# A change to a kernel

A Trainium2 kernel in raw Bass. Each change is traced through the code before it is run; then its result is given, and at the end why.

## The inputs

From the reference program:

~~~python
D_MODEL = 1024
BATCH = 1
SEQ = 256
DEPTH = 2
ATTN_HEAD_DIM = 64
ATTN_HEADS = D_MODEL // (2 * ATTN_HEAD_DIM)
ATTN_WIDTH = ATTN_HEADS * 2 * ATTN_HEAD_DIM
Q_BLOCK = 128
NUM_BUCKETS = 32
MAX_EXACT = NUM_BUCKETS // 2
MAX_DISTANCE = 128
SSD_D_INNER = 2 * D_MODEL
SSD_HEAD_DIM = 64
SSD_HEADS = SSD_D_INNER // SSD_HEAD_DIM
SSD_GROUPS = 4
SSD_D_STATE = 128
SSD_CONV = 4
SSD_CHUNK = 128
SSD_CONV_DIM = SSD_D_INNER + 2 * SSD_GROUPS * SSD_D_STATE
SSD_IN_DIM = 2 * SSD_D_INNER + 2 * SSD_GROUPS * SSD_D_STATE + SSD_HEADS
FFN_DIM = D_MODEL * 7 // 2
N_EXPERTS = 8
TOP_K = 2
NORM_EPS = 1e-6
kernel_name = "hybrid_diffattn_ssd_moe"
_drawn_inputs = setup_inputs
def setup_inputs(seed: int = 0) -> dict:
    key = jax.random.key(seed)
    ks = iter(jax.random.split(key, 40))
    n_even = (DEPTH + 1) // 2
    n_odd = DEPTH // 2
    def nrm(shape, scale):
        return jax.random.normal(next(ks), shape, jnp.float32) * scale
    def gain(shape):
        return 1.0 + nrm(shape, 0.02)
    dt0 = jnp.exp(jax.random.uniform(next(ks), (n_odd, SSD_HEADS), jnp.float32)
                  * (math.log(0.1) - math.log(0.001)) + math.log(0.001))
    dt_bias = dt0 + jnp.log(-jnp.expm1(-dt0))
    a_log = jnp.log(jax.random.uniform(next(ks), (n_odd, SSD_HEADS), jnp.float32, minval=1.0, maxval=16.0))
    return {
        "x": nrm((BATCH, SEQ, D_MODEL), 1.0),
        "rel_bias": nrm((NUM_BUCKETS, ATTN_HEADS), 0.5),
        "norm_mix": gain((DEPTH, D_MODEL)),
        "norm_ffn": gain((DEPTH, D_MODEL)),
        "attn_w_in": nrm((n_even, D_MODEL, 3 * ATTN_WIDTH), D_MODEL ** -0.5),
        "attn_q_gain": gain((n_even, ATTN_HEAD_DIM)),
        "attn_k_gain": gain((n_even, ATTN_HEAD_DIM)),
        "attn_lambda": nrm((n_even, 4, ATTN_HEAD_DIM), 0.1),
        "attn_subln": gain((n_even, 2 * ATTN_HEAD_DIM)),
        "attn_w_out": nrm((n_even, ATTN_WIDTH, D_MODEL), ATTN_WIDTH ** -0.5),
        "ffn_w_gate": nrm((n_even, D_MODEL, FFN_DIM), D_MODEL ** -0.5),
        "ffn_w_up": nrm((n_even, D_MODEL, FFN_DIM), D_MODEL ** -0.5),
        "ffn_w_down": nrm((n_even, FFN_DIM, D_MODEL), FFN_DIM ** -0.5),
        "ssd_w_in": nrm((n_odd, D_MODEL, SSD_IN_DIM), D_MODEL ** -0.5),
        "ssd_conv_w": nrm((n_odd, SSD_CONV, SSD_CONV_DIM), SSD_CONV ** -0.5),
        "ssd_conv_b": nrm((n_odd, SSD_CONV_DIM), 0.02),
        "ssd_dt_bias": dt_bias,
        "ssd_a_log": a_log,
        "ssd_d": gain((n_odd, SSD_HEADS)),
        "ssd_norm": gain((n_odd, SSD_D_INNER)),
        "ssd_w_out": nrm((n_odd, SSD_D_INNER, D_MODEL), SSD_D_INNER ** -0.5),
        "moe_router": nrm((n_odd, D_MODEL, N_EXPERTS), D_MODEL ** -0.5),
        "moe_w_gate": nrm((n_odd, N_EXPERTS, D_MODEL, FFN_DIM), D_MODEL ** -0.5),
        "moe_w_up": nrm((n_odd, N_EXPERTS, D_MODEL, FFN_DIM), D_MODEL ** -0.5),
        "moe_w_down": nrm((n_odd, N_EXPERTS, FFN_DIM, D_MODEL), FFN_DIM ** -0.5),
    }
def setup_inputs(seed=0):
    import zlib
    import numpy as np
    out = dict(_drawn_inputs(seed))
    spreads = {}
    factors = {}
    for name, (base, spread) in spreads.items():
        noise = np.random.default_rng([zlib.crc32(name.encode()), seed]).standard_normal(out[name].shape)
        drawn = base * np.exp(spread * noise) if base else spread * noise
        out[name] = __import__('jax').numpy.asarray(drawn.astype(out[name].dtype))
    for name, factor in factors.items():
        out[name] = (out[name] * factor).astype(out[name].dtype)
    return out
~~~

## The kernel

This version passes the check below. Parts that the changes do not touch are left out, as marked.

~~~python
import math
from contextlib import ExitStack
import numpy as np
import concourse.bass as bass
from concourse import mybir
F32 = mybir.dt.float32
F32R = mybir.dt.float32r
I32 = mybir.dt.int32
ALU = mybir.AluOpType
ACT = mybir.ActivationFunctionType
AX_X = mybir.AxisListType.X
P = 128
D = 1024
KD = D // P
T = 256
# ... lines 16 to 46 left out
NORM_MIX, NORM_FFN, CONV_B, SSD_NORM, SUBLN, Q_GAIN, K_GAIN = 0, 16, 32, 56, 72, 73, 74
# ... lines 48 to 83 left out
def conv_block(i):
    return 16 + 2 * i if i < 4 else 2 * i - 8
class Chain:
    def __init__(self, eng, sem):
        self.eng, self.sem, self.n = eng, sem, 0
# ... lines 89 to 92 left out
class Banks:
# ... lines 94 to 97 left out
    def plan(self, name, bank, tile=None):
        self.at[name] = (bank, self.count[bank], self.fulls[bank], tile)
        self.count[bank] += 1
        self.fulls[bank] += tile is None
    def claim(self, pe, name):
        b, k = self.at[name][:2]
        if k:
            pe.wait_ge(self.free[b], k)
    def finish(self, ins, name):
        assert self.at[name][3] is None
        ins.then_inc(self.full[self.at[name][0]], 1)
# ... lines 109 to 114 left out
    def release(self, ins, name):
        ins.then_inc(self.free[self.at[name][0]], 1)
    def released(self, eng, name):
        b, k = self.at[name][:2]
        eng.wait_ge(self.free[b], k + 1)
# ... lines 120 to 155 left out
def hybrid_trunk(nc, x, rel_bias, norm_mix, norm_ffn, attn_w_in, attn_q_gain, attn_k_gain, attn_lambda,
# ... lines 157 to 166 left out
    with ExitStack() as ctx:
        def sb(name, shape, dt=F32):
            return ctx.enter_context(nc.sbuf_tensor(name, shape, dt))
        def sem(name):
            return ctx.enter_context(nc.semaphore(name))
        cst = sb("cst", [P, NCONST])
        colA = sb("colA", [P, 96])
        colB = sb("colB", [P, 80])
# ... lines 175 to 197 left out
        mem = sb("mem", [P, SLOT_AT + RING * SLOT])
# ... lines 199 to 222 left out
        (xsT, BT, CT, xd, cbm, mix, cvb, wdt, dtv, dta, da, acs, alog, rg) = carve(
            [(16, T), (4, T), (4, T), (2, 2 * 512), (2, T + P), (HPG, T + P), (2, 512), (KD, SH), (TT, SH), (TT, SH),
             (TT, 2 * SH), (TT, SH), (2, SH), (2, T)], *LAYER)
        zr = slot_mem(3).rearrange("p (b t) -> p b t", b=16)
        xr = slot_mem(3)[:, 2048:4096].rearrange("p (b n) -> p b n", b=4)
# ... lines 228 to 257 left out
        def C(name, n=P):
            a, b = CONSTS[name]
            return cst[0:n, a:b]
        bank = [ctx.enter_context(nc.psum_tensor(f"bank{b}", [P, 512], F32)) for b in range(8)]
# ... lines 262 to 267 left out
        B = Banks(full, free, dense_tile_end)
        DENSE_NORM = {("attn_out", 1): 1, ("ffn_down", NC_F - 1): 2}
        CONV_TILES = [("ssd_b", 0), ("ssd_c", 0)] + [("ssd_x", t) for t in range(4)]
        CORE_AT = {("ssd_x", 3): 0, ("ssd_z", 0): 1, ("ssd_z", 1): 2, ("ssd_z", 2): 3}
        B.plan("mix", 2)
        for i in range(4):
            B.plan(("x", i), 4 + i)
        B.plan("rowsB", 4), B.plan("rowsA", 5), B.plan("dcol", 6), B.plan("ubias", 7)
        B.plan(("ms", 0), 6)
        for at in range(28):
            if at in QK_MEAN_AT:
                for hf in range(2):
                    B.plan(("qk_ms", 2 * QK_MEAN_AT[at] + hf), QK_MEAN_BANK[QK_MEAN_AT[at]] + hf)
            if at in SCORES_AT:
                for m in range(2):
                    B.plan(("s", SCORES_AT[at], m), 4 + m)
            if at in TURN_AT:
                B.plan(("at", TURN_AT[at]), 6)
            if at in VALUES_AT:
                B.plan(("o", VALUES_AT[at]), VALUES_BANK[VALUES_AT[at]])
            if at in O_MEAN_AT:
                B.plan(("o_ms", O_MEAN_AT[at]), O_MEAN_BANK[O_MEAN_AT[at]])
            if at % 4 == 0 and at < 24:
                t = at // 4
                for hf in range(2):
                    if t < 4:
                        B.plan(("qk", 2 * t + hf), 2 * (t % 2) + hf, ("attn_k" if t % 2 else "attn_q", t // 2))
                    else:
                        B.plan(("v", 2 * t - 8 + hf), 2 * (t % 2) + hf, ("attn_v", t - 4))
        for b in range(4):
            B.plan(("attn_acc", b), b, ("attn_out", 1) if b == 3 else None)
        B.plan(("ms", 1), 0)
        for c in range(NC_F):
            for hf in range(2):
                B.plan(("g", c, hf), 4 + hf, ("ffn_gate", c)), B.plan(("u", c, hf), 6 + hf, ("ffn_up", c))
        for b in range(4):
            B.plan(("ffn_acc", b), b, ("ffn_down", NC_F - 1) if b == 3 else None)
        B.plan(("ms", 2), 0), B.plan("dt", 1), B.plan("acs", 2)
# ... lines 306 to 313 stand in the diff
                else:
                    B.plan(("conv", 10 + hf), CORE_BANKS[g][hf], CONV_TILES[5])
# ... lines 316 to 328 stand in the diff
            B.plan(("ssd_acc", b), b, ("ssd_out", 3) if b == 3 else None)
        XNAT_BANK = {0: 5, 2: 6, 1: 7, 3: 0}
        B.plan("logits", 4)
        for i, b in XNAT_BANK.items():
            B.plan(("xnat", i), b)
        B.plan("rank", 2), B.plan("list0", 7)
        dense_uses = list(B.count)
        J = Banks(full, free, None)
        for c in range(NC_F):
            J.plan(("g", c), c % 2), J.plan(("hidT", c), 6)
        J.plan(("gather", 0), 1), J.plan(("gather", 1), 3)
        J.plan("list", 7)
# ... lines 341 to 384 left out
        qk_sq, qk_rstd = sem("qk_sq"), sem("qk_rstd")
        lam_dot, lam_exp, lam_ready = sem("lam_dot"), sem("lam_exp"), sem("lam_ready")
        logit_ready, p_ready, attn_ready = sem("logit_ready"), sem("p_ready"), sem("attn_ready")
# ... lines 388 to 394 stand in the diff
        place_ready = sem("place_ready")
        list_ready, this_ready = sem("list_ready"), sem("this_ready")
        in_h_rows, in_hrow = sem("in_h_rows"), sem("in_hrow")
# ... lines 398 to 408 left out
        SOURCE = {
# ... lines 410 to 413 left out
            "ssd_z": lambda t: cols(W_IN, 512 * t), "ssd_x": lambda t: cols(W_IN, DI + 512 * t),
# ... lines 415 to 433 left out
        def _(sp):
# ... lines 435 to 440 left out
            for src, part, r0, c0 in (
                    (norm_ffn.rearrange("i (b p) -> (i b) p", p=P), 1, NORM_FFN, 0),
                    (ssd_conv_b[0].rearrange("(b p) -> b p", p=P), 1, CONV_B, 0),
# ... lines 444 to 461 left out
            def job_tiles(e, job, first):
                for m, (kind, c) in enumerate(ET):
# ... lines 464 to 466 left out
                    elif slot == 3:
                        B.ready(sp, ("y_ms", GROUPS - 1))
# ... lines 469 to 483 left out
        def _(pool):
            B.released(pool, "ubias")
# ... lines 486 to 489 left out
            B.released(pool, ("attn_acc", 3))
# ... lines 491 to 496 left out
            nc.gpsimd.tensor_tensor(wdt[:, :, :], wdt[:, :, :],
                                    colB[:, NORM_MIX + KD:NORM_MIX + 2 * KD].unsqueeze(2).broadcast_to([P, KD, SH]),
                                    ALU.mult).then_inc(wdt_ready, 1)
            pool.wait_ge(in_router, 16)
            nc.gpsimd.tensor_tensor(router[:, :, :], router[:, :, :],
                                    colB[:, NORM_FFN + KD:NORM_FFN + 2 * KD].unsqueeze(2).broadcast_to([P, KD, E]),
                                    ALU.mult).then_inc(router_ready, 1)
            for c in range(NC_F):
                for hf in range(2):
                    pool.wait_ge(gate_silu_done, 2 * c + hf + 1)
# ... lines 507 to 512 stand in the diff
            pool.wait_ge(token_rate, 1)
            pool.dma_start(gain_row, norm_ffn[1:2, :].broadcast_to([P, D])).then_inc(in_gain_row, 16)
            pool.wait_ge(rows_ready, 4)
# ... lines 516 to 518 left out
            def add_rows(job):
# ... lines 520 to 522 left out
                pool.indirect_dma_start(out[0], bass.IndirectOffsetOnAxis(this_token, 0), ynat[0:SLOTS, :], None,
                                        compute_op=ALU.add).then_inc(summed, 16)
# ... lines 525 to 548 left out
        def _(pe):
            def mm(o, lhsT, rhs, start, stop, shared=False):
                return nc.tensor.matmul(o, lhsT, rhs, start=start, stop=stop, skip_group_check=shared)
# ... lines 552 to 567 left out
            B.finish(nc.tensor.transpose(bank[2][:, 0:16], rows[0:16, 1, :], cst[0:16, 0:16]), "mix")
            pe.wait_ge(in_x, 16)
            for i in range(4):
                B.claim(pe, ("x", i))
                for j in range(2):
                    for tt in range(TT):
                        last = nc.tensor.transpose(bank[4 + i][:, j * T + tt * P:j * T + (tt + 1) * P],
                                                   xin[:, tt, (2 * i + j) * P:(2 * i + j + 1) * P], C("ident"))
                B.finish(last, ("x", i))
            def mean_of_sum(n):
                b = B.at["ms", n][0]
                B.claim(pe, ("ms", n))
                pe.wait_ge(in_const, 16)
                pe.wait_ge(sum_ready, n + 1)
                mm(bank[b][:, 0:T], C("mean_d"), sqT[:, 0, :], True, True)
                for tt in range(TT):
                    last = mm(bank[b][:, T + tt:T + tt + 1], sqT[:, 0, tt * P:(tt + 1) * P], C("mean_d")[:, 0:1],
                              True, True)
                B.finish(last, ("ms", n))
            def keep_busy(b, products, width=512, moving=cst):
                for _ in range(products):
                    mm(bank[b][:, 0:width], C("ident"), moving[:, 0:width], True, True)
# ... lines 590 to 604 left out
            def down(acc, tile, first, last_tile, between=None):
                if acc == "attn_acc":
                    act = in2[2 * tile[1]]
                else:
                    act, n = row_input(tile)
                    if tile == ("ffn_down", NC_F - 1):
                        B.claim(pe, ("conv", 0))
# ... lines 612 to 631 left out
            def attention(at):
# ... lines 633 to 646 left out
                if at in QK_MEAN_AT:
                    for hf in range(2):
                        i = 2 * QK_MEAN_AT[at] + hf
                        B.claim(pe, ("qk_ms", i))
                        pe.wait_ge(qk_sq, i + 1)
                        B.finish(mm(bank[B.at["qk_ms", i][0]][:, :], C("mean_hd"), sqb[:, hf, :], True, True), ("qk_ms", i))
                if at in SCORES_AT:
                    h = SCORES_AT[at]
                    pe.wait_ge(qk_done, 4 if h < 4 else 8)
                    for m in range(2):
                        B.claim(pe, ("s", h, m))
                        q, k = qT[HD * m:HD * (m + 1), h, :], kT[HD * m:HD * (m + 1), h, :]
                        mm(bank[4 + m][:, 0:P], q[:, 0:P], k[:, 0:P], True, True)
                        B.finish(mm(bank[4 + m][:, P:P + T], q[:, P:T], k[:, :], True, True), ("s", h, m))
                if at in TURN_AT:
                    h = TURN_AT[at]
                    B.claim(pe, ("at", h))
                    pe.wait_ge(attn_ready, h + 1)
                    for j in range(3):
                        last = nc.tensor.transpose(bank[6][:, j * P:(j + 1) * P], A[:, h % 2, j * P:(j + 1) * P],
                                                   C("anti"))
                    B.finish(last, ("at", h))
                if at in VALUES_AT:
                    b = VALUES_AT[at]
                    B.claim(pe, ("o", b))
                    for tt in range(TT):
                        B.released(pe, ("v", 2 * (b // 2) + tt))
                    for h in (2 * b, 2 * b + 1):
                        B.released(pe, ("at", h))
# ... lines 676 to 678 left out
                    B.finish(last, ("o", b))
                if at in O_MEAN_AT:
                    b = O_MEAN_AT[at]
                    B.claim(pe, ("o_ms", b))
                    pe.wait_ge(o_sq, b + 1)
                    B.finish(mm(bank[O_MEAN_BANK[b]][:, :], C("mean_v"), qT[:, 2 * b:2 * b + 2, :], True, True), ("o_ms", b))
            for t in range(6):
                tile = DT[t]
                for q in range(4):
                    attention(4 * t + q)
                    if q == 0:
                        for i in (2 * t, 2 * t + 1):
                            B.claim(pe, ("qk", i) if t < 4 else ("v", i - 8))
# ... lines 692 to 706 left out
            for tile in DT[DENSE[("ffn_gate", 0)]:DENSE[("ffn_down", NC_F - 1)] + 1]:
# ... lines 708 to 710 left out
                else:
                    b0 = 4 if kind == "ffn_gate" else 6
                    for hf in range(2):
                        B.claim(pe, (kind[4], c, hf))
# ... lines 715 to 718 left out
            def step_products():
                pe.wait_ge(wdt_ready, 1)
                B.claim(pe, "dt")
                for b in range(4):
                    B.released(pe, ("ffn_acc", b))
# ... lines 724 to 727 left out
                B.finish(last, "dt")
            def decay_products():
                B.claim(pe, "acs")
                pe.wait_ge(da_ready, 1)
                columns, by_head = bank[2][:, 0:TT * SH], bank[2][0:2 * SH, TT * SH:TT * SH + T]
                mm(columns[:, 0:SH], C("upto"), da[:, 0, 0:SH], True, True)
                mm(columns[:, SH:2 * SH], C("upto"), da[:, 1, 0:SH], True, False)
                mm(columns[:, SH:2 * SH], C("ones"), da[:, 0, 0:SH], False, True)
                upto_ones = cst[:, CONSTS["upto"][0]:CONSTS["ones"][1]]
                mm(by_head, da[:, 0, :], upto_ones, True, False)
                B.finish(mm(by_head[:, P:T], da[:, 1, :], C("upto"), False, True), "acs")
            def group_inputs(g):
                pe.wait_ge(conv_out, 4 + 2 * g + 2)
                for c in range(TT):
                    B.claim(pe, ("xn", g, c))
                    for b in range(4):
                        last = nc.tensor.transpose(bank[B.at["xn", g, c][0]][:, b * P:(b + 1) * P],
                                                   xsT[:, 4 * g + b, c * P:(c + 1) * P], C("ident"))
# ... lines 746 to 753 stand in the diff
                    B.claim(pe, ("ab", g, half, i))
                    for j in range(2):
                        h = g * HPG + 4 * half + 2 * i + j
                        last = mm(bank[7 - i][:, j * T:(j + 1) * T], pick[:, h:h + 1].broadcast_to([2 * SH, P]),
                                  acsT, True, True)
                    B.finish(last, ("ab", g, half, i))
            def group_output(g):
                for half in range(2):
                    B.claim(pe, ("y", g, half))
# ... lines 763 to 769 left out
                    B.finish(last, ("y", g, half))
            for t, tile in enumerate(CONV_TILES[:-1]):
                banks = (4 + (2 * t) % 4, 5 + (2 * t) % 4)
                for hf in range(2):
                    B.claim(pe, ("conv", 2 * t + hf))
                for q in range(4):
                    if t == 1 and q == 1:
                        mean_of_sum(2)
                    if t == 1 and q == 2:
                        step_products()
                    if t == 2 and q == 0:
# ... lines 781 to 806 stand in the diff
                        B.claim(pe, ("y_ms", g + 1))
                        pe.wait_ge(y_sum, g + 1)
                        B.finish(mm(bank[5 + g][:, 0:T], C("mean_g"), zr[:, 4 * g + 4, :], True, True), ("y_ms", g + 1))
# ... lines 810 to 813 left out
            B.claim(pe, "logits")
            for b in range(4):
                B.released(pe, ("ssd_acc", b))
# ... lines 817 to 821 left out
            B.finish(last, "logits")
            for i in XNAT_BANK:
                B.claim(pe, ("xnat", i))
                for k in range(4):
                    last = nc.tensor.transpose(bank[XNAT_BANK[i]][:, k * P:(k + 1) * P],
                                               xT[:, 4 * (i % 2) + k, (i // 2) * P:(i // 2 + 1) * P], C("ident"))
                B.finish(last, ("xnat", i))
            B.claim(pe, "rank")
            pe.wait_ge(sel_ready, 1)
            sel = oh[:, 2, :]
            mm(bank[2][:, 0:2 * E], C("before"), sel[:, 0:2 * E], True, False)
            mm(bank[2][:, E:2 * E], C("ones"), sel[:, 0:E], False, True)
            mm(bank[2][:, 2 * E:3 * E], C("ones"), sel[:, 0:E], True, False)
            B.finish(mm(bank[2][:, 2 * E:3 * E], C("ones"), sel[:, E:2 * E], False, True), "rank")
            keep_busy(3, 2, T)
            def gather_first():
                pe.wait_ge(place_ready, 1)
                for half in range(2):
                    b = 1 + 2 * half
                    for tt in range(TT):
                        B.released(pe, ("xnat", 2 * tt + half))
# ... lines 843 to 853 left out
            def first_list():
                pe.wait_ge(table_ready, 1)
                B.claim(pe, "list0")
                B.finish(slot_list(), "list0")
# ... lines 858 to 937 left out
        def _(act):
# ... lines 939 to 942 left out
            def logs_and_exps():
                nc.scalar.preload_act_table_set("natural_log_exp_and_others")
# ... lines 945 to 1032 left out
            def silu_gate(c):
                for hf in range(2):
                    B.released(act, ("g", c, hf))
                    fn(sg[:, 2 * (c % 2) + hf, :], sg[:, 2 * (c % 2) + hf, :], ACT.Silu).then_inc(gate_silu_done, 1)
# ... lines 1037 to 1042 left out
            def conv_first_tap(t, halves):
                for i in halves:
                    B.released(act, ("conv", i))
                    if i >= 2:
                        act.wait_ge(conv_out, i - 1)
                    for j in range(2):
                        blk = conv_block(i) + j
                        last = fn(cvb[:, i % 2, j * T:(j + 1) * T], xr[:, i % 4, j * T:(j + 1) * T], ACT.Identity,
                                  bias=colB[:, CONV_B + blk:CONV_B + blk + 1], scale=colA[:, 72 + blk:73 + blk])
                    last.then_inc(conv_first, 1)
            def conv_silu(k):
                act.wait_ge(taps_done, k + 1)
                dest = BT if k < 2 else CT if k < 4 else xsT
                at = 2 * k - (0 if k < 2 else 4 if k < 4 else 8)
                fn(dest[:, at:at + 2, :], cvb[:, k % 2, :], ACT.Silu).then_inc(conv_out, 1)
            def ssd_decays():
# ... lines 1059 to 1062 left out
                fn(dta[:, :, :], dta[:, :, :], ACT.Ln, bias=C("one")).then_inc(sp_ln, 1)
# ... lines 1064 to 1068 left out
            def core(g, half):
                B.released(act, "acs")
                if g:
                    B.ready(act, ("y", g - 1, 1))
                for i in range(2):
                    B.ready(act, ("ab", g, half, i))
# ... lines 1075 to 1080 left out
                    B.release(last, ("ab", g, half, i))
                for i in range(2):
                    B.released(act, ("ab", g, half, i))
                o = mix[:, 4 * half:4 * half + 4, :]
                fn(o, o, ACT.Exp, scale=-1.0).then_inc(dec_ready, 1)
            def gate_silu(groups):
                for g in groups:
                    for hf in range(2):
                        B.released(act, ("z", g, hf))
                    fn(zr[:, 4 * g:4 * g + 4, :], zr[:, 4 * g:4 * g + 4, :], ACT.Silu).then_inc(z_silu, 1)
            def gated_squares(groups):
                for g in groups:
                    act.wait_ge(gated, g + 1)
                    fn(zr[:, 4 * g:4 * g + 4, :], xsT[:, 4 * g:4 * g + 4, :], ACT.Square).then_inc(y_sq, 1)
            def y_rms(g):
                B.ready(act, ("y_ms", g))
                if g >= 2:
                    act.wait_ge(y_ready, g - 1)
                B.release(fn(rg[:, g % 2, :], bank[B.at["y_ms", g][0]][:, 0:T], ACT.Ln, bias=C("eps")), ("y_ms", g))
                B.released(act, ("y_ms", g))
                fn(rg[:, g % 2, :], rg[:, g % 2, :], ACT.Exp, scale=-0.5).then_inc(y_rstd, 1)
            def y_hi(g):
                act.wait_ge(y_ready, g + 1)
                if g in (1, 2):
                    dense_tile_end(act, ("ssd_z", 3))
# ... lines 1106 to 1108 left out
            def constant_columns():
                for name, dest, src in (("rowsB", colB[:, 16:ROWS_B], bank[4][:, 16:ROWS_B]),
                                        ("rowsA", colA[:, :], bank[5][:, 0:96]),
# ... lines 1112 to 1114 left out
                    B.release(nc.scalar.copy(dest, src), name)
            B.ready(act, "mix")
            B.release(nc.scalar.copy(colB[:, 0:16], bank[2][:, 0:16]), "mix")
            B.released(act, "mix")
# ... lines 1119 to 1122 left out
            for n, (kind, t) in enumerate(DT):
# ... lines 1124 to 1139 left out
                    hidden_hi(before[1] + 1)
                if before == ("ssd_c", 0):
                    decay_rows()
                    conv_silu(0)
# ... lines 1144 to 1154 stand in the diff
                    y_rms(0)
                if before == ("ssd_z", 3):
                    logs_and_exps()
                    y_rms(1)
# ... lines 1159 to 1169 left out
                    squares(1)
                if before == ("ffn_down", NC_F - 1):
                    raw_hi(2, 2)
                    raw_hi(2, 3)
# ... lines 1174 to 1186 stand in the diff
                if before == ("ssd_z", 3):
                    gated_squares([2])
                    nc.scalar.preload_act_table(ACT.Silu)
                    gate_silu([3])
                attention(4 * n + 1)
                split(n + 1, 0)
                if before == ("ssd_z", 2):
                    y_hi(0)
                    nc.scalar.preload_act_table(ACT.Silu)
                    gate_silu([2])
                if before == ("ssd_z", 3):
# ... lines 1198 to 1205 left out
                if (kind, t) == ("ffn_up", 0):
                    logs_and_exps()
                    token_rms(1, T + TT)
                    silu_gate(0)
                if (kind, t) == ("ssd_c", 0):
# ... lines 1211 to 1221 stand in the diff
                if n == 0:
                    act.wait_ge(lam_dot, 2)
                    fn(small[:, 22:24], small[:, 20:22], ACT.Exp).then_inc(lam_exp, 1)
                if (kind, t) == ("ffn_down", NC_F - 2):
                    hidden_hi(NC_F - 1)
                if (kind, t) == ("ssd_c", 0):
                    ssd_decays()
                if before in CONV_TILES[1:-2]:
# ... lines 1230 to 1237 stand in the diff
            def router_turns():
                for i, b in XNAT_BANK.items():
                    B.ready(act, ("xnat", i))
                    B.release(nc.scalar.copy(xnat[:, i // 2, (i % 2) * 512:(i % 2 + 1) * 512], bank[b][:, :]), ("xnat", i))
                for tt in range(TT):
                    B.released(act, ("xnat", 2 * tt))
                    B.released(act, ("xnat", 2 * tt + 1))
# ... lines 1245 to 1247 left out
                chain.link(fn(squared, squared, ACT.Ln, bias=C("eps"), scale=1.0 / D))
                fn(cj[:, :, JOBS + 1], squared, ACT.Exp, scale=-0.5).then_inc(token_rate, 1)
            def gathered_first():
                for half in range(2):
                    gather_ready(act, half, 0)
                    for q in range(4):
                        d = 4 * half + q
                        last = fn(hTg[:, 0, d, :], bank[1 + 2 * half][:, q * SLOTS:(q + 1) * SLOTS], ACT.Identity,
                                  scale=colB[:, NORM_FFN + KD + d:NORM_FFN + KD + d + 1])
                    last.then_inc(hg_hi, 1)
            def second_weight():
                act.wait_ge(top_diff, 1)
                fn(tw[:, 1, 0:TT], tw[:, 0, 0:TT], ACT.Exp).then_inc(top_exp, 1)
                nc.scalar.preload_act_table(ACT.Silu)
# ... lines 1262 to 1274 left out
            def job_body(job, first=False):
# ... lines 1276 to 1288 left out
                def silu_gate(c):
# ... lines 1290 to 1292 left out
                    fn(esg[0:SLOTS, c % 2, :], bank[c % 2][0:SLOTS, :], ACT.Silu, scale=this_rate)\
# ... lines 1294 to 1323 left out
        def _(dve):
# ... lines 1325 to 1329 left out
            def take_x(i):
                B.ready(dve, ("x", i))
                B.release(V_.tensor_copy(xT[:, 2 * i:2 * i + 2, :], bank[4 + i][:, :]), ("x", i))
            def bias_and_skip_tables():
# ... lines 1334 to 1336 left out
                ts_(small[0:SH, 0:16], C("pair_of", SH), small[0:SH, 16:17], None, ALU.mult).then_inc(relb_set, 1)
# ... lines 1338 to 1388 left out
            def lam():
                dve.wait_ge(lam_exp, 1)
                link(tt_(small[:, 24:25], small[:, 23:24], small[:, 22:23], ALU.subtract))
                ts_(small[:, 24:25], small[:, 24:25], -LAMBDA_INIT, None, ALU.add).then_inc(lam_ready, 1)
# ... lines 1393 to 1413 left out
            def scale_values(b):
# ... lines 1415 to 1417 left out
                B.release(stt(out=oT[:, pair, :], in0=bank[VALUES_BANK[b]][:, :].rearrange("p (a t) -> p a t", a=2),
                              scalar=small[:, 26:27], in1=qT[:, pair, :], op0=ALU.mult, op1=ALU.mult), ("o", b))
                B.released(dve, ("o", b))
                V_.tensor_copy(small[:, 31:32], small[:, 24:25]).then_inc(o_ready, 1)
            def attention(at):
                if at in O_SCALE_AT and O_SCALE_AT[at] == 0:
                    scale_values(0)
                if at in WEIGHTS_AT:
# ... lines 1426 to 1436 left out
                    for qb in range(2):
                        a, n = qb * P, P + qb * P
                        last = stt(out=A[:, h % 2, a:a + n], in0=L[:, h % 2, 384 + a:384 + a + n],
                                   scalar=s[:, 12 + qb:13 + qb], in1=A[:, h % 2, a:a + n], op0=ALU.mult,
                                   op1=ALU.add)
                    last.then_inc(attn_ready, 1)
                if at in RAW_SCALE_AT:
                    t = RAW_SCALE_AT[at]
                    dve.wait_ge(rstd_ready, 1)
                    for hf in range(2):
# ... lines 1447 to 1453 left out
                        B.release(tt_(out, src, rate, ALU.mult), ("qk", i))
                if at in QK_SCALE_AT:
                    t = QK_SCALE_AT[at]
                    dest, gain = (kT, colB[:, K_GAIN:K_GAIN + 1]) if t % 2 else (qT, small[:, 25:26])
# ... lines 1458 to 1470 left out
            def gate_scale(c):
                dve.wait_ge(rstd_ready, 2)
                for hf in range(2):
                    B.ready(dve, ("g", c, hf))
                    B.release(per_token(two(sg[:, 2 * (c % 2) + hf, :]), two(bank[4 + hf][:, :])), ("g", c, hf))
            def hidden(c):
                for hf in range(2):
# ... lines 1478 to 1481 left out
                    B.release(tt_(hid[:, c % 2, 2 * hf:2 * hf + 2, :],
# ... lines 1483 to 1486 left out
            def step_sizes():
# ... lines 1488 to 1490 left out
                for c in range(TT):
                    last = stt(out=dtv[:, c, :], in0=bank[1][:, c * P:c * P + SH], scalar=rstd[:, T + c:T + c + 1],
                               in1=alog[:, 1, :], op0=ALU.mult, op1=ALU.add)
                B.release(last, "dt")
                B.released(dve, "dt")
                stt(out=dta[:, :, :], in0=dtv[:, :, :], scalar=-1.0, in1=dtv[:, :, :], op0=ALU.mult,
                    op1=ALU.max).then_inc(sp_abs, 1)
            def decays():
                dve.wait_ge(sp_ln, 1)
                link(stt(out=dtv[:, :, :], in0=dtv[:, :, :], scalar=0.0, in1=dta[:, :, :], op0=ALU.max, op1=ALU.add))
# ... lines 1501 to 1506 left out
            def decay_sums():
                dve.wait_ge(acs_hi, 1)
                link(V_.tensor_copy(acs[:, :, :], bank[2][:, 0:TT * SH].rearrange("p (c h) -> p c h", c=TT)))
                B.release(tt_(acsT[SH:2 * SH, :], bank[2][SH:2 * SH, TT * SH:TT * SH + T],
                              acsT[SH:2 * SH, :].bitcast(F32), ALU.subtract), "acs")
            def conv_scale(i):
                dve.wait_ge(rstd_ready, 3)
                B.ready(dve, ("conv", i))
                if i >= 4:
# ... lines 1516 to 1522 stand in the diff
                        blk = conv_block(i) + j
                        o = cvb[:, i % 2, j * T + sh:(j + 1) * T]
                        last = stt(out=o, in0=xr[:, i % 4, j * T:(j + 1) * T - sh],
                                   scalar=colA[:, 24 * tap + blk:24 * tap + blk + 1], in1=o, op0=ALU.mult, op1=ALU.add)
                    if tap < 2:
                        link(last)
                last.then_inc(taps_done, 1)
            def core_inputs(g):
                for c in range(TT):
                    B.ready(dve, ("xn", g, c))
                    if g >= 2 and c == 0:
                        B.ready(dve, ("y", g - 2, 1))
                    B.release(tt_(xd[:, g % 2, c * 512:(c + 1) * 512].rearrange("p (h d) -> p h d", d=HD),
                                  bank[B.at["xn", g, c][0]][:, :].rearrange("p (h d) -> p h d", d=HD),
                                  dtv[:, c, g * HPG:(g + 1) * HPG].unsqueeze(2).broadcast_to([P, HPG, HD]), ALU.mult),
# ... lines 1538 to 1544 stand in the diff
                o = mix[:, 4 * half:4 * half + 4, :]
                tt_(o, o, cbm[:, g % 2, :].unsqueeze(1).broadcast_to([P, 4, T + P]), ALU.mult).then_inc(m_ready, 1)
            def skip(g):
                for half in range(2):
                    B.ready(dve, ("y", g, half))
                    for j in range(2):
                        blk = 4 * g + 2 * half + j
                        last = stt(out=xsT[:, blk, :], in0=xsT[:, blk, :], scalar=dcol[:, blk:blk + 1],
                                   in1=bank[1 + half][:, j * T:(j + 1) * T], op0=ALU.mult, op1=ALU.add)
                    B.release(last, ("y", g, half))
            def scale_z(g):
                for hf in range(2):
                    B.ready(dve, ("z", g, hf))
                    at = 4 * g + 2 * hf
                    B.release(per_token(zr[:, at:at + 2, :], two(bank[B.at["z", g, hf][0]][:, :])), ("z", g, hf))
            def gate(groups):
                for g in groups:
                    dve.wait_ge(z_silu, g + 1)
                    for half in range(2):
                        B.released(dve, ("y", g, half))
                    tt_(xsT[:, 4 * g:4 * g + 4, :], xsT[:, 4 * g:4 * g + 4, :], zr[:, 4 * g:4 * g + 4, :],
                        ALU.mult).then_inc(gated, 1)
            def sum_gated(groups):
                for g in groups:
                    dve.wait_ge(y_sq, g + 1)
                    link(tt_(zr[:, 4 * g:4 * g + 2, :], zr[:, 4 * g:4 * g + 2, :], zr[:, 4 * g + 2:4 * g + 4, :], ALU.add))
                    tt_(zr[:, 4 * g, :], zr[:, 4 * g, :], zr[:, 4 * g + 1, :], ALU.add).then_inc(y_sum, 1)
            def ssd_norm(g):
                dve.wait_ge(y_rstd, g + 1)
                for b in range(4):
                    blk = 4 * g + b
                    last = stt(out=xsT[:, blk, :], in0=xsT[:, blk, :],
                               scalar=colB[:, SSD_NORM + blk:SSD_NORM + blk + 1], in1=rg[:, g % 2, :],
# ... lines 1578 to 1588 left out
            raw_lo(0, 1)
            split(0, 1)
            for n, (kind, t) in enumerate(DT):
                before = DT[n - 1]
# ... lines 1593 to 1600 stand in the diff
                    attention(4 * n)
                    split(n, 2)
# ... lines 1603 to 1613 stand in the diff
                if before in (("attn_out", 1), ("ffn_down", NC_F - 1)):
                    acc = "attn_acc" if before[0] == "attn_out" else "ffn_acc"
                    for b in range(3):
                        residual(acc, b)
# ... lines 1618 to 1628 left out
                if before == ("ssd_z", 3):
                    scale_z(3)
                if before in CONV_TILES[1:-1]:
                    i = CONV_TILES.index(before)
                    conv_scale(2 * i)
                    conv_scale(2 * i + 1)
                if before in CONV_TILES[1:-1]:
                    conv_taps(2 * i)
# ... lines 1637 to 1644 stand in the diff
                    raw_lo(DENSE_NORM[before], 2)
                scores(4 * n + 1)
                if n in SPLIT_LAST:
                    attention(4 * n + 1)
# ... lines 1649 to 1651 left out
                    sum_squares(0)
                if before in (("attn_out", 1), ("ffn_down", NC_F - 1)):
                    raw_lo(DENSE_NORM[before], 3)
                if before == ("ssd_z", 1):
# ... lines 1656 to 1663 stand in the diff
                    ssd_norm(2)
                if before == ("ssd_out", 1):
                    ssd_norm(3)
                if n not in SPLIT_LAST:
# ... lines 1668 to 1672 left out
                if before == ("ssd_z", 2):
                    y_lo(0)
                    sum_gated([1])
                if before == ("ssd_z", 3):
# ... lines 1677 to 1688 left out
                if (kind, t) == ("ssd_c", 0):
                    conv_scale(0)
                    conv_scale(1)
                    conv_taps(0)
                    step_sizes()
                if (kind, t) in CORE_AT:
                    core(CORE_AT[kind, t], 0)
# ... lines 1696 to 1706 left out
                if (kind, t) == ("ffn_down", NC_F - 2):
                    hidden_lo(NC_F - 1)
                if (kind, t) == ("ssd_c", 0):
                    decays()
# ... lines 1711 to 1716 stand in the diff
                    gate([2])
                if before == ("ssd_z", 3):
                    gate([3])
            def first_lo(q):
# ... lines 1721 to 1730 left out
            order = C("rank_of")
# ... lines 1732 to 1734 left out
            B.release(V_.tensor_copy(lg_, bank[4][:, 0:TT * P].rearrange("p (t e) -> p t e", e=P)[:, :, 0:E]), "logits")
            B.released(dve, "logits")
# ... lines 1737 to 1747 left out
            link(V_.tensor_reduce(above, beats.rearrange("p n a f -> p n (a f)"), AX_X, ALU.add))
            ts_(oh[:, 2, :], above, 2.0, None, ALU.is_lt).then_inc(sel_ready, 1)
            dve.wait_ge(sel_ready, 1)
            token = C("token").unsqueeze(2).broadcast_to([P, TT, E])
            sign, rest, rest_token, at = (per_expert(tw[:, j, :]) for j in (11, 2, 5, 6))
            ts_(sign, sel, 2.0, -1.0, ALU.mult, ALU.add)
            ts_(rest, sel, -1.0, 1.0, ALU.mult, ALU.add)
# ... lines 1755 to 1759 left out
            link(stt(out=lg2, in0=oh1, scalar=-3e38, in1=lg_, op0=ALU.mult, op1=ALU.add))
# ... lines 1761 to 1766 left out
            link(tt_(at, at, rest, ALU.add))
            place = rj[:, :, 0:E]
            link(tt_(place, at, rest_token, ALU.add))
            def places(job):
                for tt in range(TT):
                    last = ts_(Pm[:, tt, :], C("slot_no"), rj[:, tt, bass.ds(job, 1)], None, ALU.is_equal)
                last.then_inc(place_ready, 1)
            def pass_places():
                link(V_.tensor_reduce(tw[:, 0, E:E + 1], bank[2][:, 2 * E:3 * E], AX_X, ALU.max))
                B.release(ts_(flag[:, 0:1], tw[:, 0, E:E + 1], float(SLOTS), None, ALU.is_gt), "rank")
                B.released(dve, "rank")
# ... lines 1778 to 1784 left out
            def later_places():
                for p in range(1, PASSES):
                    later = rj[:, :, p * E:(p + 1) * E]
                    link(ts_(under, place, float(p * SLOTS), float(T), ALU.is_lt, ALU.mult))
                    link(stt(out=later, in0=place, scalar=-float(p * SLOTS), in1=under, op0=ALU.add, op1=ALU.add))
                V_.memset(rj[:, :, JOBS:JOBS + 1], -1.0)
            def two_weights():
                dve.wait_ge(top_exp, 1)
                link(ts_(den, tw[:, 1, 0:TT], 1.0, None, ALU.add))
# ... lines 1794 to 1796 left out
            def combined_weights():
                tt_(comb, oh1, w1.unsqueeze(2).broadcast_to([P, TT, E]), ALU.mult)
                link(tt_(tmp, oh2, w2.unsqueeze(2).broadcast_to([P, TT, E]), ALU.mult))
                link(tt_(comb, comb, tmp, ALU.add))
# ... lines 1801 to 1805 left out
                V_.tensor_copy(cj[:, :, 0:1], C("token").unsqueeze(2)).then_inc(table_ready, 1)
            def gathered_first():
                for half in range(2):
# ... lines 1809 to 1811 left out
                    for q in range(4):
                        d = 4 * half + q
                        last = stt(out=hTg[:, 1, d, :], in0=bank[b][:, q * SLOTS:(q + 1) * SLOTS],
                                   scalar=colB[:, NORM_FFN + KD + d:NORM_FFN + KD + d + 1],
# ... lines 1816 to 1941 left out
~~~

## The check

Each version is built for the chip and then run in the instruction-level simulator with its race detector on. The run must end, and the outputs must be finite and agree with the reference within bounds. A version can fail by a data race, a semaphore race, a deadlock, NaN or inf, wrong values, a read of memory that it has not written, or a refusal by the build. The simulator fills memory that was never written with NaN and refuses most reads of bytes that still belong to an earlier tile.

## Change 1, to the kernel above

~~~diff
--- before.py
+++ after.py
@@ -306,8 +306,8 @@
         for i in range(10):
             B.plan(("conv", i), 4 + i % 4, CONV_TILES[i // 2])
         CORE_BANKS = [(0, 3), (4, 5), (0, 3), (4, 5)]
+        TURNED_BANK = [(1, 4), (1, 0), (1, 4), (1, 0)]
         for g in range(GROUPS):
-            B.plan(("xn", g, 0), 7), B.plan(("cb", g), 6), B.plan(("xn", g, 1), 1)
             for hf in range(2):
                 if g:
                     B.plan(("z", g - 1, hf), CORE_BANKS[g][hf], ("ssd_z", g - 1))
@@ -316,13 +316,15 @@
             if g:
                 for half in range(2):
                     B.plan(("y", g - 1, half), 1 + half)
-            for half in range(2):
-                for i in range(2):
-                    B.plan(("ab", g, half, i), 7 - i)
-        B.plan(("y_ms", 0), 0)
+            for i in range(2):
+                B.plan(("ab", g, 0, i), 7 - i)
+            B.plan(("xn", g, 0), TURNED_BANK[g][0]), B.plan(("cb", g), 2), B.plan(("xn", g, 1), TURNED_BANK[g][1])
+            for i in range(2):
+                B.plan(("ab", g, 1, i), 7 - i)
         B.plan(("z", 3, 0), 6, ("ssd_z", 3)), B.plan(("z", 3, 1), 7, ("ssd_z", 3))
         for half in range(2):
             B.plan(("y", 3, half), 1 + half)
+        B.plan(("y_ms", 0), 0)
         for g in range(1, GROUPS):
             B.plan(("y_ms", g), 4 + g)
         for b in range(4):
@@ -388,7 +390,7 @@
         o_sq, o_rstd, o_ready, o_hi, o_lo = sem("o_sq"), sem("o_rstd"), sem("o_ready"), sem("o_hi"), sem("o_lo")
         sp_abs, sp_ln, a_exp, da_ready, acs_hi = (sem(n) for n in (
             "sp_abs", "sp_ln", "a_exp", "da_ready", "acs_hi"))
-        conv_first, conv_out = sem("conv_first"), sem("conv_out")
+        conv_first, conv_first_late, conv_out = sem("conv_first"), sem("conv_first_late"), sem("conv_out")
         dec_ready, m_ready = sem("dec_ready"), sem("m_ready")
         z_silu, gated, y_sq, y_sum, y_rstd, y_ready = (sem(n) for n in ("z_silu", "gated", "y_sq", "y_sum", "y_rstd", "y_ready"))
         top_diff, top_exp, sel_ready, flag_ready = (sem(n) for n in ("top_diff", "top_exp", "sel_ready", "flag_ready"))
@@ -507,6 +509,15 @@
                     s_ = sg[:, 2 * (c % 2) + hf, :].rearrange("p (a t) -> p a t", a=2)
                     nc.gpsimd.tensor_tensor(s_, s_, rstd[:, 0:T].unsqueeze(1).broadcast_to([P, 2, T]),
                                             ALU.mult).then_inc(gate_scaled, 1)
+            for i in range(8, 12):
+                B.released(pool, ("conv", i))
+                pool.wait_ge(conv_out, i - 1)
+                for j in range(2):
+                    blk = conv_block(i) + j
+                    last = nc.gpsimd.tensor_scalar(cvb[:, i % 2, j * T:(j + 1) * T], xr[:, i % 4, j * T:(j + 1) * T],
+                                                   colA[:, 72 + blk:73 + blk], colB[:, CONV_B + blk:CONV_B + blk + 1],
+                                                   ALU.mult, ALU.add)
+                last.then_inc(conv_first_late, 1)
             for i in XNAT_BANK:
                 B.released(pool, ("xnat", i))
             pool.dma_start(out[0].rearrange("(a p) n -> p a n", p=P), xnat[:, :, :]).then_inc(summed, 16)
@@ -746,8 +757,8 @@
                     B.finish(last, ("xn", g, c))
                     if c == 0:
                         B.claim(pe, ("cb", g))
-                        mm(bank[6][:, 0:T], BT[:, g, 0:P], CT[:, g, :], True, True)
-                        B.finish(mm(bank[6][:, T:T + P], BT[:, g, P:T], CT[:, g, P:T], True, True), ("cb", g))
+                        mm(bank[2][:, 0:T], BT[:, g, 0:P], CT[:, g, :], True, True)
+                        B.finish(mm(bank[2][:, T:T + P], BT[:, g, P:T], CT[:, g, P:T], True, True), ("cb", g))
             def spread(g, half):
                 B.released(pe, "acs")
                 for i in range(2):
@@ -781,26 +792,27 @@
                         decay_products()
                     project(tile, banks, q, 2 if t == 0 else None)
             for tile, g in CORE_AT.items():
-                group_inputs(g)
                 for hf in range(2):
                     B.claim(pe, ("z", g - 1, hf) if g else ("conv", 10 + hf))
                 for q in range(4):
                     project(tile, CORE_BANKS[g], q)
                     if q == 0 and g:
                         group_output(g - 1)
+                    if q == 1:
+                        group_inputs(g)
                     if q % 2 == 0:
                         spread(g, q // 2)
-            B.claim(pe, ("y_ms", 0))
-            pe.wait_ge(y_sq, 1)
-            for b in range(4):
-                last = mm(bank[0][:, 0:T], C("mean_g"), zr[:, b, :], b == 0, b == 3)
-            B.finish(last, ("y_ms", 0))
             for hf in range(2):
                 B.claim(pe, ("z", 3, hf))
             for q in range(4):
                 project(("ssd_z", 3), (6, 7), q)
                 if q == 0:
                     group_output(3)
+                    B.claim(pe, ("y_ms", 0))
+                    pe.wait_ge(y_sq, 1)
+                    for b in range(4):
+                        last = mm(bank[0][:, 0:T], C("mean_g"), zr[:, b, :], b == 0, b == 3)
+                    B.finish(last, ("y_ms", 0))
             def mean_of_next_group(g):
                 def at(q):
                     if q == 0 and g < GROUPS - 1:
@@ -1144,11 +1156,14 @@
                 if before in CONV_TILES[1:-1]:
                     i = CONV_TILES.index(before)
                     conv_silu(2 * i - 1)
-                    conv_first_tap(i, (2 * i, 2 * i + 1))
-                if before == ("ssd_x", 3):
-                    conv_first_tap(5, (10,))
+                    if i < 4:
+                        conv_first_tap(i, (2 * i, 2 * i + 1))
+                if before == ("ssd_x", 2):
+                    logs_and_exps()
                 if before == ("ssd_z", 1):
                     nc.scalar.preload_act_table(ACT.Silu)
+                    conv_silu(10)
+                    conv_silu(11)
                     gate_silu([0, 1])
                     logs_and_exps()
                 if before == ("ssd_z", 2):
@@ -1174,13 +1189,8 @@
                     squares(2)
                 if before == ("ssd_x", 3):
                     nc.scalar.preload_act_table(ACT.Silu)
+                    conv_silu(8)
                     conv_silu(9)
-                    conv_first_tap(5, (11,))
-                    logs_and_exps()
-                if before == ("ssd_z", 0):
-                    nc.scalar.preload_act_table(ACT.Silu)
-                    conv_silu(10)
-                    conv_silu(11)
                     logs_and_exps()
                 if before == ("ssd_z", 2):
                     gated_squares([1])
@@ -1211,11 +1221,10 @@
                     logs_and_exps()
                     token_rms(2, T + TT)
                     conv_first_tap(0, (0, 1))
-                if (kind, t) == ("ssd_x", 3):
-                    conv_silu(8)
-                    logs_and_exps()
                 if (kind, t) in CORE_AT:
                     core(CORE_AT[kind, t], 0)
+                if before == ("ssd_z", 1):
+                    gated_squares([0])
                 attention(4 * n + 2)
                 split(n + 1, 1)
                 attention(4 * n + 3)
@@ -1230,8 +1239,6 @@
                     conv_silu(2 * CONV_TILES.index(before))
                 if (kind, t) in CORE_AT:
                     core(CORE_AT[kind, t], 1)
-                if before == ("ssd_z", 1):
-                    gated_squares([0])
                 if before == ("ssd_z", 3):
                     gated_squares([3])
                     logs_and_exps()
@@ -1516,7 +1523,10 @@
                     dve.wait_ge(taps_done, i - 3)
                 B.release(per_token(two(xr[:, i % 4, :]), two(bank[B.at["conv", i][0]][:, :])), ("conv", i))
             def conv_taps(i):
-                dve.wait_ge(conv_first, i + 1)
+                if i < 8:
+                    dve.wait_ge(conv_first, i + 1)
+                else:
+                    dve.wait_ge(conv_first_late, i - 7)
                 for tap in range(3):
                     sh = 3 - tap
                     for j in range(2):
@@ -1538,7 +1548,7 @@
                               ("xn", g, c))
                     if c == 0:
                         B.ready(dve, ("cb", g))
-                        B.release(tt_(cbm[:, g % 2, :], bank[6][:, 0:T + P],
+                        B.release(tt_(cbm[:, g % 2, :], bank[2][:, 0:T + P],
                                       cst[:, CONSTS["upto"][0]:CONSTS["upto_again"][1]], ALU.mult), ("cb", g))
             def core(g, half):
                 dve.wait_ge(dec_ready, 2 * g + half + 1)
@@ -1593,8 +1603,11 @@
                 scores(4 * n)
                 if before == ("ssd_c", 0):
                     decay_sums()
-                if (kind, t) in CORE_AT:
-                    core_inputs(CORE_AT[kind, t])
+                if before == ("ssd_x", 3):
+                    conv_scale(10)
+                    conv_scale(11)
+                if before[0] == "ssd_z" and before[1] < 3:
+                    scale_z(before[1])
                 if before in CORE_AT:
                     core(CORE_AT[before], 1)
                 if n in SPLIT_LAST:
@@ -1603,11 +1616,6 @@
                 else:
                     split(n, 2)
                     attention(4 * n)
-                if before == ("ssd_x", 3):
-                    conv_scale(10)
-                    conv_scale(11)
-                if before[0] == "ssd_z" and before[1] < 3:
-                    scale_z(before[1])
                 if n == 0:
                     bias_and_skip_tables()
                     raw_lo(0, 2)
@@ -1637,8 +1645,9 @@
                 if before == ("ssd_x", 3):
                     conv_taps(9)
                 if before == ("ssd_z", 0):
-                    conv_taps(10)
                     conv_taps(11)
+                if before in CORE_AT:
+                    skip(CORE_AT[before])
                 if before == ("ssd_out", 0):
                     sum_gated([3])
                 if before in (("attn_out", 1), ("ffn_down", NC_F - 1)):
@@ -1656,8 +1665,8 @@
                     gate([0])
                 if before == ("ssd_z", 2):
                     ssd_norm(0)
-                if before in CORE_AT:
-                    skip(CORE_AT[before])
+                if (kind, t) in CORE_AT:
+                    core_inputs(CORE_AT[kind, t])
                 if before == ("ssd_z", 3):
                     ssd_norm(1)
                 if before == ("ssd_out", 0):
@@ -1711,6 +1720,8 @@
                     conv_taps(1)
                 if before in CONV_TILES[1:-2]:
                     conv_taps(2 * CONV_TILES.index(before) + 1)
+                if before == ("ssd_x", 3):
+                    conv_taps(10)
                 if before == ("ssd_z", 1):
                     gate([1])
                 if before == ("ssd_z", 2):
~~~

### Trace

1. The diff, in order.
 - Plan: `xn` goes to `TURNED_BANK` (bank 1, then 4 or 0), `cb` from bank 6 to 2. `ab(g,0)` is planned before them, and `y_ms 0` after `y 3`.
 - New semaphore `conv_first_late`.
 - Pool: first taps of conv 8..11 (`xr`, `cvb`, `colA`, `colB`).
 - PE: `cb` products in bank 2, `group_inputs(g)` after `project` q 1, `y_ms 0` inside `ssd_z 3` q 0.
 - ACT: late first taps removed; `conv_silu` 8, 10 and 11, table loads and `gated_squares([0])` moved.
 - DVE: `conv_taps` waits split, `cbm` read from bank 2. `conv_scale` 10/11, `scale_z` and `skip` are earlier, `core_inputs` is later, `conv_taps(10)` moves.

2. Does plan order match PE claim order on each bank?
 - Bank 1: `dt`, `xn(0,0)`, `y(0,0)`, `xn(1,0)`, `y(1,0)`, up to `y(3,0)`. PE runs `group_output(g-1)` at q 0 and `group_inputs(g)` at q 1, the same order.
 - Bank 2: `acs`, `cb 0`, `y(0,1)`, `cb 1`, and so on, matching.
 - Bank 4: conv 8, `xn(0,1)`, `z(0,0)`, `xn(2,1)`, `z(2,0)`.
 - Bank 0: conv 10, `xn(1,1)`, `z(1,0)`, `xn(3,1)`, `y_ms 0`, `ssd_acc 0`.
 - Banks 6 and 7 take four `ab` uses each, then `z 3`.
 - The projection pair (0,3) coincides with `xn` in bank 4, and pair (4,5) with bank 0, so no open accumulation is overwritten.

3. Are the Pool's taps fed and ordered?
 - i=8 waits `released(("conv", 8))` and `conv_out >= 7`, so silu 6 has read `cvb[0]`. i=9 needs 8, i=10 needs 9, and i=11 needs 10 (silu 9).
 - DVE waits `conv_first_late` for i-7 = 1, 2, 3, 4. Only the Pool increments it.
 - All four operands are SBUF. The Trainium skill's PSUM page bars GpSimd from PSUM only, and none is used. The product and bias match the removed `Identity` activation.
 - `xr` overlays `zr` blocks 8..15. `scale_z(2)` and `scale_z(3)` overwrite them after DVE has waited for late taps 1..4. This closes.
 - `colA` is copied by ACT far earlier, and the waits on `conv_out` follow those copies on ACT.

4. Is there a cycle at `ssd_x 3` (g=0)?
 - PE q 0 does `spread(0,0)`, needing conv 6 and 7 released. q 1 needs `conv_out >= 6`, `dt` and `acs` released, and conv 8 released by `conv_scale(8)`, which precedes `core_inputs(0)` on DVE.
 - `conv_taps(8)` needs late 1, whose `conv_out` 7 comes from silu 6 one tile earlier.
 - ACT `core(0,0)` needs only `ab`. `spread(0,1)` then gets its banks. No cycle.

5. Middle trip, `ssd_z 0` (g=1).
 - DVE runs `conv_scale` 10/11, `core(0,1)`, `conv_taps(9)` and `skip(0)`. `skip(0)` releases banks 1 and 2 for `group_inputs(1)`, and `core_inputs(1)` stands after it.
 - ACT silu 8 and 9 need `taps_done` 9 and 10, both produced earlier. At the end `conv_taps(10)` needs late 3, hence `conv_out` 9. No cycle.
 - At `ssd_z 1`, `group_inputs(2)` needs `conv_out` 10 and bank 4, freed by `scale_z(0)`. Both arrive.

6. Last trips.
 - At `ssd_z 2`, silu 10 and 11 find `taps_done` 11 and 12, so `group_inputs(3)` gets 12. Bank 0 is freed by `scale_z(1)`. `gate([0])` gets `z_silu` 1 from `gate_silu([0, 1])`, and `gated_squares([0])` gets `gated` 1.
 - At `ssd_z 3`, `y_ms 0` follows `group_output(3)`. That waits for DVE work fed by ACT's `core(3,1)`, queued in the previous tile, before ACT waits in `y_rms(0)`. No cycle.

7. Is `xd` reused safely? `core_inputs(g)` with g>=2 waits for `("y", g - 2, 1)`, so buffer g%2 has been consumed. The late `skip(g)` reads `xsT` after `y` is full, and PE finished its turns before that. Both close.

8. What orders the write of `cbm` before `core` reads it? `core_inputs(g)` writes `cbm[:, g % 2, :]` by `tt_` and increments bank `cb`'s free semaphore. `core(g, 0)` executes only `dve.wait_ge(dec_ready, 2 * g + half + 1)` and then reads `cbm`. There is no `released(dve, ("cb", g))`. The order must come through `dec_ready`.
 - Before the change `cb(g)` held bank 6 and `ab(g,0,1)` was the next use of bank 6. The `cb` release fed PE's `claim` of `ab`, whose full count fed ACT's `core`, whose `dec_ready` fed DVE. The read was ordered by that chain.
 - After it, `cb(g)` is in bank 2 and the next claimant is `y(g,1)`, which comes after both `core` halves. `ab(g,0,*)` is issued at q 0, before `group_inputs(g)` at q 1. For g=0, `dec_ready` can reach 1 before `cb 0` is even computed, so the wait says nothing about `cbm`.

9. Does another wait supply the order?
 - For g=0, ACT's `core(0,0)` waits on `acs` and `ab`, both before the `cbm` write. PE's `spread(0,1)` waits only on ACT's release of `ab(0,0)`. For g=2, `ready(("y", 1, 1))` is also older.
 - On DVE itself, after `cbm` come the c=1 `xd` product and then the tail of the tile. The printed `link`s belong to `conv_taps`: `conv_taps(8)` stands before `core_inputs(0)`, and `conv_taps(10)` after `core(1,0)`. The body under `n not in SPLIT_LAST` and the body of `split` are left out, so a covering wait there is not visible.

10. Is DVE program order enough? The Trainium skill's VectorE page says that the DRAIN does not make a same-engine read-after-write safe, and that a semaphore or an intervening DVE op removes the staleness measured. An intervening op exists here, but that measurement is not an ordering edge. The kernel itself waits on its own writes: `dve.wait_ge(sel_ready, 1)` straight after its producer, and `B.released(dve, ("y", g, half))` in `gate`, long after `skip`. The `cbm` pair was covered indirectly and is now uncovered.

11. Weighing. Bank order, Pool taps, late counts and progress all close, and values would be right if DVE's order held. An exposed access is the `cbm` read in `core(g, 0)`, first at g=0, whose ordering ran through bank 6. The forecast is a data race reported on `cbm`, with some doubt left by the omitted `split` lines.

Verdict before the run: it fails with a data race (chance of passing: 31 in 100).

### Result

The version failed with a data race.

~~~text
RaceCondition: Single-core race (core 0)
READ(mem) without proper synchronization with prior op WRITE(mem) which is DVE instruction #453, but this READ is only synchronized with DVE instructions through #448.
Prior Instruction I-11270 : DVE TensorTensor wait:S[full2]>=6 out=[dt.float32@mem_set+10240:[[34816, 128], [1, 384]]] in=[dt.float32@bank2_set:[[512, 128], [1, 384]], dt.float32@cst_set+896:[[1532, 128], [1, 384]]] op=AluOpType.mult  update:S[free2]++1
Current Instruction I-11277 : DVE TensorTensor wait:S[dec_ready]>=1 out=[dt.float32@mem_set+11008:[[34816, 128], [1, 1536]]] in=[dt.float32@mem_set+11008:[[34816, 128], [1, 1536]], dt.float32@mem_set+10240:[[34816, 128], [0, 4], [1, 384]]] op=AluOpType.mult  update:S[m_ready]++1
~~~

## Trying a fix

Step 8 found this fault. Instruction #453 (I-11270) is the `cbm` write at `mem_set+10240`, with `full2` and `free2` of bank 2. I-11277 is `core(0, 0)`: even with its `dec_ready>=1` it is synchronized with DVE only through #448. A repair can make `core` wait for the `cb` release.

~~~diff
--- before.py
+++ after.py
@@ -1553,4 +1553,5 @@
             def core(g, half):
                 dve.wait_ge(dec_ready, 2 * g + half + 1)
+                B.released(dve, ("cb", g))
                 o = mix[:, 4 * half:4 * half + 4, :]
                 tt_(o, o, cbm[:, g % 2, :].unsqueeze(1).broadcast_to([P, 4, T + P]), ALU.mult).then_inc(m_ready, 1)
~~~

The new wait counts the increment attached to the `cbm` write, so the read is ordered after it for every g. That increment precedes `core(g, 0)` on DVE, so no cycle appears. The next increment of `free2`, for `y(g, 1)`, comes from `skip(g)` after both halves, so no count is ambiguous. The write two groups later waits for `y(g, 1)`. The doubt left is a second fault in the left-out lines or the moved `y_ms 0`. Chance of passing: 85 in 100.

The patched version passed the check.

The run confirms that waiting for the `cb` release orders the `cbm` read, and that neither a race nor a deadlock in the simulated run was hidden behind the first fault; the patched version was not run on a chip. The patch cures the fault. `core` waits in both halves, though by `core(g, 1)` the count is already met, so no printed overlap and no part of the change is given up.

## Why change 1 failed

The deciding rule comes from the message: DVE queue order does not order a write before a later DVE read of the same bytes; a wait must imply the write, or an explicit drain must stand between.

Before the change that wait was indirect. `cb(g)` and `ab(g, 0, 1)` shared bank 6, so PE could claim the bank only after the `cb` release, and `dec_ready` followed from that claim.

The Trainium skill's VectorE page agrees that such a read can be stale, but reports that one intervening DVE op removed the staleness measured. The c=1 `xd` product always stands between the two. By that measurement a chip would likely read fresh data, so the objection is probably the checker's alone; not run on a chip.

The trace in hindsight. The forecast was right. Step 8 decided it, by finding that `cb` had moved out of bank 6 and that `core` never waits on its release.

Step 2 is false at "four `ab` uses each": four groups times two halves give eight uses in bank 6 and eight in bank 7. Step 5 is false at "both produced earlier": `taps_done` 10 comes from `conv_taps(9)` in the same tile, which is fed by late 2 and `conv_out` 8, so there is still no cycle. Step 4 is false at "needs only `ab`" and step 9 at "waits only on": ACT's `core` and PE's `spread` both wait for the release of `acs` as well. That release is older than the `cbm` write, so neither conclusion changes. Step 9 is also too narrow at "The printed `link`s belong to `conv_taps`": `decays`, `decay_sums` and `sum_gated` show `link`s too, but no printed call of them stands between `core_inputs(0)` and `core(0, 0)`.

Steps 9 and 11 left open a covering wait in the omitted lines; the message settles that none covers #453. Step 10 held that an intervening DVE op is not an ordering edge, and the message confirms this for the checker. The bank order, counts and progress that the trace found sound fit the pass of the patched version.

To carry over. When a PSUM tile moves to another bank or its products move in the issue order, list every access, on the same engine or another, that relied on the old bank's claim and release chain, and check that its remaining wait still implies the access it must follow.
